# A change to a kernel

A Trainium2 kernel in raw Bass. Each change is traced through the code before it is run; then its result is given, and at the end why.

## The inputs

From the reference program:

~~~python
D_MODEL = 1024
BATCH = 1
SEQ = 512
DEPTH = 1
MEM_LEN = 256
N_HEADS_MLA = 8
QK_NOPE_DIM = 64
QK_ROPE_DIM = 32
QK_HEAD_DIM = QK_NOPE_DIM + QK_ROPE_DIM
V_HEAD_DIM = 64
Q_LORA_RANK = 3 * D_MODEL // 8
KV_LORA_RANK = D_MODEL // 4
MLA_WIDTH = N_HEADS_MLA * V_HEAD_DIM
CONV_WIDTH = D_MODEL // 2
CONV_K = 3
N_HEADS_MEM = 4
MEM_HEAD_DIM = 128
MEM_WIDTH = N_HEADS_MEM * MEM_HEAD_DIM
N_BRANCH = 3
ROPE_BASE = 10000.0
Q_BLOCK = 128
EPS = 1e-6
IN_SIZES = (Q_LORA_RANK, KV_LORA_RANK, QK_ROPE_DIM,
            CONV_WIDTH, CONV_WIDTH, CONV_WIDTH,
            MEM_WIDTH,
            MLA_WIDTH, CONV_WIDTH, MEM_WIDTH,
            N_BRANCH * D_MODEL)
IN_WIDTH = sum(IN_SIZES)
HEAD_DIM = 64
N_FOX_HEADS = 8
N_DIL_HEADS = 8
FOX_WIDTH = N_FOX_HEADS * HEAD_DIM
DIL_WIDTH = N_DIL_HEADS * HEAD_DIM
MIX_WIDTH = FOX_WIDTH + DIL_WIDTH
IN_WIDTH_2 = 3 * FOX_WIDTH + N_FOX_HEADS + 3 * DIL_WIDTH
DILATION_PATTERNS = ((128, 1), (512, 4), (2048, 16))
RMS_EPS = 1e-6
def setup_inputs(seed=0):
    out = dict(first_inputs(seed))
    for name, value in second_inputs(seed + 1).items():
        if name != "x":
            out[name + "_2"] = value
    return out
def setup_inputs(seed=0):
    import zlib
    import numpy as np
    out = dict(_drawn_inputs(seed))
    spreads = {}
    factors = {'q_norm_g': 5.464,
     'kv_norm_g': 4.503,
     'q_head_g': 5.471,
     'k_head_g': 5.435,
     'mem_norm_g': 4.305,
     'mem_q_g': 5.167,
     'mem_k_g': 5.284,
     'conv_b': 3.089,
     'norm1_g_2': 4.041,
     'b_forget_2': 50.408,
     'norm2_g_2': 2.898}
    for name, (base, spread) in spreads.items():
        noise = np.random.default_rng([zlib.crc32(name.encode()), seed]).standard_normal(out[name].shape)
        drawn = base * np.exp(spread * noise) if base else spread * noise
        out[name] = __import__('jax').numpy.asarray(drawn.astype(out[name].dtype))
    for name, factor in factors.items():
        out[name] = (out[name] * factor).astype(out[name].dtype)
    return out
~~~

## The kernel

This version passes the check below. Parts that the changes do not touch are left out, as marked.

~~~python
from contextlib import ExitStack
import numpy as np
import concourse.bass as bass
from concourse import mybir
F32 = mybir.dt.float32
F32R = mybir.dt.float32r
BF16 = mybir.dt.bfloat16
U32 = mybir.dt.uint32
I32 = mybir.dt.int32
ALU = mybir.AluOpType
ACT = mybir.ActivationFunctionType
AX = mybir.AxisListType
P = 128
D = 1024
KD = D // P
T = 512
TB = T // P
MEM = 256
MB = MEM // P
HEADS = 8
QL, KVL = 3, 2
NOPE, ROPE = 64, 32
QKD = NOPE + ROPE
HALF = ROPE // 2
DH = 64
MEM_HEADS = 4
EPS = 1e-6
ATT2 = 16
# ... lines 29 to 38 left out
BIG = 3.0e38
# ... lines 40 to 45 left out
NCOLS = _n
CN = {}
# ... lines 48 to 53 left out
NKEEP = CN["msf"]
LOADS = []
PROJ = []
STEPS = []
TEMPS = {}
POST_OF = []
def build_schedule():
    if STEPS:
        return
    def load(kind, i, n):
        LOADS.append((kind, i, n))
        return len(LOADS) - 1
    def proj(kind, i, loads, temp=False):
        n = len(PROJ)
        PROJ.append((kind, i, loads))
        if temp:
            TEMPS[n] = len(TEMPS)
            POST_OF.append(None)
        STEPS.append(("proj", n))
        return n
    posts = [0]
    def post(kind, i, ns):
# ... lines 76 to 79 left out
    def tile(kind, i, k, m, temp=False):
        return proj(kind, i, [load(kind, i, k * m)], temp)
    def pre_q(h):
        tile("uq", h, QL, QKD)
    def pre_k(h):
        tile("uk", h, KVL, NOPE)
    conv_ns = []
    def conv_part(c):
        conv_ns.append(tile("conv", c, KD, P, True))
# ... lines 89 to 94 stand in the diff
            STEPS.append(("cast",))
    tile("kpe", 0, KD, QKD)
# ... lines 97 to 103 left out
    L = load("uv", 0, KVL * 512)
    for tb in range(TB):
# ... lines 106 to 109 left out
        key = {"qm": "mq", "mk": "mk"}[pairs[n][0]] + str(pairs[n][1]) if n >= 0 else None
# ... lines 111 to 115 left out
    def mem_values():
        STEPS.append(("sq", f"mk{MEM_HEADS - 1}"))
        Ls = [load("mv", c, 1024) for c in range(4)]
        for tb in range(MB):
# ... lines 120 to 170 left out
    def gate(i):
        n = tile("gate", i, KD, P, i < 4)
        if i < 4:
            post("gate", i, [n])
    for h in range(MEM_HEADS):
# ... lines 176 to 182 left out
        for kb in range(MB):
            STEPS.append(("PV", a, kb))
        STEPS.append(("O", a))
        gate(2 * h + 1)
    for i in range(4):
# ... lines 188 to 206 stand in the diff
    qk2(0, 1)
    for qb in range(TB):
        STEPS.append(("S", 12, qb))
    qk2(1, 0)
    STEPS.append(("M", 12))
    for j in range(ATT2):
# ... lines 213 to 226 left out
        STEPS.append(("PV", a, 2))
        between()
# ... lines 229 to 238 stand in the diff
            elif j % 2 == 1 and j // 2 + 2 < 8:
                qk2(j // 2 + 2, 0)
# ... lines 241 to 252 stand in the diff
    if key == "mem":
        return KD, D, MEM
# ... lines 255 to 260 left out
    if key.startswith("mk"):
        return 1, P, MEM
    return 1, QKD, T
def program(nc, t_in, out):
    build_schedule()
    ctx = ExitStack()
# ... lines 267 to 274 stand in the diff
                    return buffer
        low = place("low", 0, [LOW], F32)
        blocks = place("blocks", LOW, [SB - LOW], F32)
        TAIL = LOW + 16384 + 4096
        staged = place("staged", LOW, [16384], F32)
        v_raw = place("v_raw", LOW + 12288, [4, D], F32)
        tail = place("tail", TAIL, [SB - TAIL], F32)
        def region(off, n, k=None, of=None):
            at, base = of or ((low, 0) if off < LOW else (blocks, LOW))
            v = at[:, off - base:off - base + n]
            return v if k is None else v.rearrange("p (k n) -> p k n", k=k)
        xT = region(0, 4096, KD)
        hT = region(4096, 4096, KD)
# ... lines 288 to 291 left out
        o += NCOLS + NCOLS % 2
        msf = region(o, 64).bitcast(BF16)
        mtf = region(o + 64, 64).bitcast(BF16)
        msd = region(o + 128, 256).bitcast(BF16)
        mtd = region(o + 384, 256).bitcast(BF16)
# ... lines 297 to 360 stand in the diff
        AF = rt(8192, 4 * T, 4)
        pq = AF
# ... lines 363 to 381 left out
        assert TAIL + 19856 <= SB
        stage = staged[:, :].rearrange("p (i t) -> p i t", i=P)
        VR = v_raw
# ... lines 385 to 392 stand in the diff
        negid = const[:, CN["negid"]:CN["negid"] + P]
        ones = const[:, CN["ones"]:CN["ones"] + P]
# ... lines 395 to 413 left out
        s_init = sem("buffers_set")
        s_init2 = sem("second_block_buffers_set")
        s_w = [sem(f"weights_in_slot{i}") for i in range(NW)]
        s_proj = sem("projections_done")
        s_evac = sem("projections_evacuated")
        s_post = sem("post_steps_done")
        s_sq = sem("squares_ready")
# ... lines 421 to 426 stand in the diff
        s_tab = sem("rope_tables_done")
        s_rope = sem("rope_steps_done")
        s_S = sem("score_rows_done")
        s_max = sem("row_maxima_done")
        s_T = sem("score_columns_done")
# ... lines 432 to 434 left out
        s_O = sem("head_outputs_done")
# ... lines 436 to 470 left out
        s_hh = sem("h_high_parts")
        s_hl = sem("h_low_parts")
# ... lines 473 to 478 left out
        NORMS = [s[1] for s in STEPS if s[0] == "norm"]
        norm_no = {k: i + 1 for i, k in enumerate(NORMS)}
# ... lines 481 to 484 left out
        pi = {(k, i): n for n, (k, i, _) in enumerate(PROJ)}
# ... lines 486 to 499 left out
        tiles = [s for s in STEPS if s[0] in ("S", "T")]
        tile_no = {s: i for i, s in enumerate(tiles)}
        s_no = {s: i + 1 for i, s in enumerate(x for x in tiles if x[0] == "S")}
        t_no = {s: i + 1 for i, s in enumerate(x for x in tiles if x[0] == "T")}
        pv_no = {s[1:]: i + 1 for i, s in enumerate(x for x in STEPS if x[0] == "PV")}
        cnt_no = {s[1:]: i + 1 for i, s in enumerate(x for x in STEPS if x[0] == "T" and x[1] >= 20)}
        rope_no = {s[1:]: i + 1 for i, s in enumerate(x for x in STEPS if x[0] == "rope")}
        M_no = {s[1]: i + 1 for i, s in enumerate(x for x in STEPS if x[0] == "M")}
        O_no = {s[1]: i + 1 for i, s in enumerate(x for x in STEPS if x[0] == "O")}
        post_no = {s[1:3]: s[4] for s in STEPS if s[0] == "post"}
        last_use = {}
# ... lines 511 to 516 stand in the diff
            return kb * P if a >= 12 else 0
        def at_least(eng, sem, value):
            if not isinstance(value, int) or value > 0:
                eng.wait_ge(sem, value)
# ... lines 521 to 531 left out
        def _(sp):
            sp.dma_start(xT, t_in["xT"]).then_inc(s_x, 16)
            sp.dma_start(cols, t_in["cols"]).then_inc(s_par, 16)
            sp.dma_start(const, t_in["const"][:, 0:NKEEP]).then_inc(s_const, 16)
            def weights(L):
                kind, i, n = LOADS[L]
                if L >= NW:
                    sp.wait_ge(s_proj, last_use[L - NW] + 1)
                sp.dma_start(ring[:, L % NW, 0:n], t_in[kind][i]).then_inc(s_w[L % NW], 16)
            for L in range(len(LOADS)):
                weights(L)
                if L == NW - 1:
# ... lines 544 to 551 stand in the diff
                sp.dma_start(UR[:, slot, :], t_in["uT"][bass.ds(e, 1)].rearrange("s p n -> p (s n)"))\
                    .then_inc(s_u[slot], 16)
            def keep(e, slot):
                sp.wait_ge(s_gelu, e + 1)
                sp.dma_start(kept[bass.ds(e, 1)].rearrange("s p n -> p (s n)"), AF[:, slot, :])\
                    .then_inc(s_kept[slot], 16)
            def tile(e, slot=None):
                slot = e % 4 if slot is None else slot
                keep(e, slot)
                load_u(e + 4, slot)
# ... lines 562 to 565 left out
            sp.wait_ge(s_proj, pi[("wo2", KD - 1)] + 1)
            for e in range(4):
                load_u(e, e)
            for tb in range(TB):
# ... lines 570 to 577 left out
                for u in range(2):
                    sp.wait_ge(s_ge[u], 16 * (tb + 1))
# ... lines 580 to 597 left out
            for u in range(2):
                sp.wait_ge(s_ge[u], T // 8)
            load_group(0, 0)
            load_group(1, 1)
            sp.dma_start(gf, t_in["gf"].to_broadcast([P, D])).then_inc(s_gf, 16)
# ... lines 603 to 609 left out
            for tb in range(TB):
                sp.wait_ge(s_fin, tb + 1)
                sp.dma_start(out[tb * P:(tb + 1) * P, :], xT[:, 2 * tb:2 * tb + 2, :]
                             .rearrange("p k n -> p (k n)")).then_inc(s_out, 16)
            sp.wait_ge(s_out, 16 * TB)
        @block.gpsimd
        def _(pool):
            nc.gpsimd.memset(VA, 1.0).then_inc(s_init, 1)
            pool.wait_ge(s_init, 1)
# ... lines 619 to 642 stand in the diff
                nc.gpsimd.tensor_tensor(U2[:, slot % 2, 1].rearrange("p k e -> p (k e)"), UR[:, slot, :],
                                        U2[:, slot % 2, 0].rearrange("p k e -> p (k e)").bitcast(F32),
                                        ALU.subtract).then_inc(s_ulo, 1)
            def low_v(e, slot):
# ... lines 647 to 652 stand in the diff
            def low_parts(it, last):
                for q in range(4):
# ... lines 655 to 660 left out
        def _(pe):
            mm = nc.tensor.matmul
            def need_aux(i):
                if i >= 2:
                    pe.wait_ge(s_auxfree[i % 2], i // 2)
            def proj(n):
# ... lines 667 to 699 stand in the diff
                elif kind == "uk":
                    pe.wait_ge(s_norm, norm_no["kvl"])
                    last = run(KVL, NOPE, lambda k: lat[:, QL + k, :])
                elif kind == "uv":
                    pe.wait_ge(s_norm, norm_no["kvl"])
                    last = tok(lambda k: lat[:, QL + k, i * P:(i + 1) * P], KVL, KVL)
                elif kind == "mk":
                    pe.wait_ge(s_norm, norm_no["mem"])
                    last = run(KD, P, lambda k: memT[:, k, :], N=MEM)
                elif kind == "mv":
                    pe.wait_ge(s_norm, norm_no["mem"])
                    last = tok(lambda k: memT[:, k, i * P:(i + 1) * P], KD, 2)
# ... lines 712 to 724 stand in the diff
                elif kind == "wo2":
                    def heads(k):
                        if i == 0 and k >= KD - 2:
# ... lines 728 to 737 stand in the diff
                i = auxi[("norm", key)]
                need_aux(i)
                rows = min(width, P)
                for k in range(nk):
# ... lines 742 to 748 left out
            def rope(h, which):
                i = auxi[("rope", h, which)]
                need_aux(i)
                pe.wait_ge(s_norm, norm_no[f"{'qk'[which]}{h}"])
# ... lines 753 to 770 left out
            def S(a, qb):
                q, k, K, _ = operands(a)
# ... lines 773 to 783 left out
                ps = score_bank(("S", a, qb))
                N = (qb + 1) * P if a >= 12 else n_keys(a) * P
# ... lines 786 to 799 left out
            def T_(a, kb):
                q, k, _, K = operands(a)
# ... lines 802 to 804 left out
                ps = score_bank(("T", a, kb))
                c0 = q0(a, kb)
                kk = k[0:K, kb * P:(kb + 1) * P]
# ... lines 808 to 815 left out
            def PV(a, kb):
# ... lines 817 to 824 left out
                nk = n_keys(a)
# ... lines 826 to 902 left out
            def outputs(g, half):
                pe.wait_ge(s_vlo, g * 2 + 2)
                pe.wait_ge(s_alo, g * 2 + 2)
                for u in range(8):
                    tb, dh = u // 2, u % 2
                    at_least(pe, s_ea, g * 8 + (u - 3))
                    for e in (2 * half, 2 * half + 1):
                        for wa, wv in ((0, 0), (0, 1), (1, 0)):
                            last = mm(bank[2 + u % 4][:, :], A2[:, e, wa, tb * P:(tb + 1) * P],
# ... lines 912 to 918 stand in the diff
                lists_out(tb)
                def with_gates(it, _):
# ... lines 921 to 938 left out
        def _(act):
            A = nc.scalar.activation
            chain = [0]
            def link(ins):
                chain[0] += 1
                ins.then_inc(s_rc, 1)
# ... lines 945 to 953 left out
            def evac(n):
                kind, i, _ = PROJ[n]
                act.wait_ge(s_proj, n + 1)
                ps = pj[n % 2]
# ... lines 958 to 980 left out
                elif kind == "uk":
                    if i == 0:
                        act.wait_ge(s_evac, pi[("kpe", 0)] + 1)
                    nc.scalar.copy(km1[NOPE:QKD, i % 2, :], lat[NOPE:QKD, 5, :])
                    nc.scalar.copy(km1[0:NOPE, i % 2, :], ps[0:NOPE, :]).then_inc(s_evac, 1)
                elif kind in ("uv", "v2"):
                    if kind == "uv":
                        act.wait_ge(s_init, 1)
                    if kind == "v2" and i >= TB:
                        act.wait_ge(s_init2, 5)
# ... lines 991 to 993 left out
                    nc.scalar.copy(V[:, i % TB, 1:HEADS:2, DH:P], src[:, 1:HEADS:2, :]).then_inc(s_evac, 1)
                elif kind == "gate":
                    A(memgate[:, i - 4, :], ps[:, :], ACT.Silu).then_inc(s_evac, 1)
                elif kind == "qm":
                    nc.scalar.copy(mq[:, i, :], ps[:, :]).then_inc(s_evac, 1)
                elif kind == "mk":
                    nc.scalar.copy(mkT[:, i, :], ps[:, 0:MEM]).then_inc(s_evac, 1)
                elif kind == "mv":
                    nc.scalar.copy(mv[:, i, :], ps[:, :]).then_inc(s_evac, 1)
                elif kind == "qk2":
                    p, s = i // 2, i % 2
                    if i == 0:
                        act.wait_ge(s_init2, 5)
                    dst = (Q2, K2)[s]
                    scale = (DH ** -0.5, 1.0)[s]
                    for u in range(2):
                        ins = A(dst[0:DH, (2 * p + u) % 4, :], ps[u * DH:(u + 1) * DH, :], ACT.Copy, scale=scale)
                    ins.then_inc(s_evac, 1)
                else:
                    assert kind == "wq"
# ... lines 1014 to 1019 stand in the diff
                    act.wait_ge(s_aux, auxi[("norm", key)] + 1)
                else:
                    act.wait_ge(s_squsd, j + 1 - sum(1 for k in sq0 if sq0[k] + norm_shape(k)[0] - 1 <= j))
            def squares(key):
                nk, width, N = norm_shape(key)
                rows = min(width, P)
                for k in range(nk):
# ... lines 1027 to 1030 left out
                    elif key == "x2":
                        act.wait_ge(s_post, post_no[("res", k)])
# ... lines 1033 to 1036 left out
                    elif key == "ql":
                        act.wait_ge(s_evac, pi[("lat", k)] + 1)
                        src = lat[:, k, :]
                    elif key == "kvl":
                        act.wait_ge(s_evac, pi[("lat", QL + k)] + 1)
# ... lines 1042 to 1045 left out
                    elif key.startswith("mq"):
                        act.wait_ge(s_evac, pi[("qm", int(key[2:]))] + 1)
                        src = mq[:, int(key[2:]), :]
                    elif key.startswith("mk"):
                        act.wait_ge(s_evac, pi[("mk", int(key[2:]))] + 1)
                        src = mkT[:, int(key[2:]), :]
                    else:
                        h = int(key[1:])
                        act.wait_ge(s_evac, pi[("u" + key[0], h)] + 1)
# ... lines 1055 to 1057 left out
                    A(sq[0:rows, j % NQ, 0:N], src, ACT.Square, scale=width ** -0.5).then_inc(s_sq, 1)
            def norm(key):
                nk, width, N = norm_shape(key)
                rows = min(width, P)
                if ("sq", key) not in STEPS:
# ... lines 1063 to 1071 stand in the diff
                act.wait_ge(s_auxfree[i % 2], i // 2 + 1)
                A(r, r, ACT.Exp, scale=-0.5).then_inc(s_rs, 1)
            def rope_tables():
                act.wait_ge(s_cos, 1)
                A(sinT[NOPE:QKD, :], rtmp[NOPE:QKD, :], ACT.Sin).then_inc(s_tab, 1)
                act.wait_ge(s_cos, 2)
                A(cosT[NOPE:QKD, :], cosT[NOPE:QKD, :], ACT.Sin).then_inc(s_tab, 1)
            def M(a):
# ... lines 1080 to 1089 left out
                nc.scalar.copy(dst, ax[i % 2][0:1, :]).then_inc(s_auxfree[i % 2], 1)
            def T_(a, kb):
                act.wait_ge(s_T, t_no[("T", a, kb)])
# ... lines 1093 to 1096 left out
                n = tile_no[("T", a, kb)]
                A(PT[:, kb, c0:T], scb[n % 3][:, c0:T], ACT.Exp, scale=scale).then_inc(s_P, 1)
            def forget(n):
                act.wait_ge(s_fmag, 1)
                link(A(zsm[0:8, 1, :], zsm[0:8, 1, :], ACT.Exp))
                A(zsm[0:8, 1, :], zsm[0:8, 1, :], ACT.Ln, bias=1.0).then_inc(s_fch, 1)
# ... lines 1103 to 1108 stand in the diff
                    norm(s[1])
                elif s[0] == "rope_tables":
# ... lines 1111 to 1115 left out
                elif s[0] == "T":
                    T_(s[1], s[2])
# ... lines 1118 to 1126 stand in the diff
                    if i >= 4:
                        act.wait_ge(s_half, i - 3)
                    nc.scalar.copy(sc[:, i % 4, :], bank[3 + i % 4][:, :]).then_inc(s_qe, 1)
            act.wait_ge(s_hx, 1)
            for b in range(8):
                nc.scalar.copy(xT[:, b, :], bank[b][:, :]).then_inc(s_hxc, 1)
            def high_u(e, slot):
                act.wait_ge(s_u[slot], (e - slot) * 4 + 16)
                at_least(act, s_hid, e - 1)
                nc.scalar.copy(U2[:, slot % 2, 0].rearrange("p k e -> p (k e)"), UR[:, slot, :]).then_inc(s_uhi, 1)
# ... lines 1137 to 1169 left out
            def expert_groups(it, last):
                for q in range(4):
# ... lines 1172 to 1184 left out
                    nc.scalar.copy(A2[:, 2 * half + 1, 0], AF[:, 2 * half + 1, :]).then_inc(s_ahi, 1)
# ... lines 1186 to 1195 left out
        def _(dve):
            V = nc.vector
            chain = [0]
            def link(ins):
                chain[0] += 1
                ins.then_inc(s_d, 1)
                dve.wait_ge(s_d, chain[0])
            ended = {}
            def end(ins, s, name):
                ended[name] = (s, ended.pop(name, (s, 0))[1] + 1)
                ins.then_inc(s, 1)
# ... lines 1207 to 1211 left out
            def norm(key):
                nk, width, N = norm_shape(key)
# ... lines 1214 to 1220 stand in the diff
                    elif key in ("x2", "h2"):
                        dst, src, g = hT[:, k, :], xT[:, k, :], col({"x2": "norm1", "h2": "norm2"}[key], k)
                    elif key == "ql":
                        dst = src = lat[:, k, :]
# ... lines 1225 to 1234 left out
                    elif key.startswith("mk"):
                        dst = src = mkT[:, int(key[2:]), :]
                        g = col("mk")
                    else:
# ... lines 1239 to 1252 stand in the diff
                c3 = float(2 * np.pi - c1 - c2)
                link(V.tensor_copy(ang, pos_i[R, :]))
                link(V.tensor_scalar(ang, ang, col("invf", 0, NOPE, QKD), None, ALU.mult))
                for which, dst in ((0, t1), (1, t2)):
# ... lines 1257 to 1268 left out
            def rope(h, which):
                i = auxi[("rope", h, which)]
                R = slice(NOPE, QKD)
# ... lines 1272 to 1274 left out
                V.tensor_tensor(rtmp[R, :], ax[i % 2][R, :], sinT[R, :], ALU.mult).then_inc(s_auxfree[i % 2], 1)
                link(V.tensor_tensor(x, x, cosT[R, :], ALU.mult))
                end(V.tensor_tensor(x, x, rtmp[R, :], ALU.add), s_rope, "s_rope")
            def S(a, qb):
                n = tile_no[("S", a, qb)]
                dve.wait_ge(s_S, s_no[("S", a, qb)])
                N = (qb + 1) * P if a >= 12 else n_keys(a) * P
# ... lines 1282 to 1293 left out
                    end(V.tensor_tensor(oT[:, a, :], ob[:, :], dtmp, ALU.mult), s_O, "s_O")
# ... lines 1295 to 1301 left out
            def post(kind, i, ns):
# ... lines 1303 to 1335 left out
                else:
# ... lines 1337 to 1340 left out
                    V.scalar_tensor_tensor(z1, z, 0.0, z0, ALU.min, ALU.subtract).then_inc(s_fmag, 1)
# ... lines 1342 to 1346 left out
            def sorted_half(i):
                dve.wait_ge(s_qe, i + 1)
                b = sc[:, i % 4, :].rearrange("p (t k) -> p t k", t=TB)
                for tb in range(TB):
                    ins = V.max(tva[:, tb, i, 0:8], b[:, tb, :])
                link(ins)
                for tb in range(TB):
                    ins = V.max_index(tia[:, tb, i, 0:8], tva[:, tb, i, 0:8], b[:, tb, :])
                link(ins)
                for tb in range(TB):
                    ins = V.match_replace(b[:, tb, :], tva[:, tb, i, 0:8], b[:, tb, :], -BIG)
                link(ins)
                for tb in range(TB):
                    ins = V.max(tva[:, tb, i, 8:16], b[:, tb, :])
                link(ins)
                for tb in range(TB):
                    ins = V.max_index(tia[:, tb, i, 8:16], tva[:, tb, i, 8:16], b[:, tb, :])
                end(ins, s_half, "s_half")
            for s in STEPS:
                if s[0] in ("norm", "rope", "O", "post", "keys"):
# ... lines 1367 to 1372 stand in the diff
                    rope(s[1], s[2])
                elif s[0] == "S":
# ... lines 1375 to 1378 left out
                    O(s[1])
                elif s[0] == "post":
# ... lines 1381 to 1390 stand in the diff
                c4 = cand.rearrange("p (h a b) -> p h a b", h=8, a=16)
                ch = cand.rearrange("p (h n) -> p h n", h=8)
# ... lines 1393 to 1395 left out
                for h in range(8):
                    ins = V.max(cs[:, h, 0:8], ch[:, h, :])
                link(ins)
                for h in range(8):
                    ins = V.max_index(ci[:, h, 0:8], cs[:, h, 0:8], ch[:, h, :])
                link(ins)
                for h in range(8):
                    ins = V.match_replace(ch[:, h, :], cs[:, h, 0:8], ch[:, h, :], -BIG)
                link(ins)
                for h in range(8):
                    ins = V.max(cs[:, h, 8:16], ch[:, h, :])
                link(ins)
                for h in range(8):
                    ins = V.max_index(ci[:, h, 8:16], cs[:, h, 8:16], ch[:, h, :])
# ... lines 1410 to 1413 left out
                V.tensor_tensor(e3, cs, cs[:, :, 0:1].to_broadcast([P, 8, 16]), ALU.subtract).then_inc(s_sm, 1)
# ... lines 1415 to 1433 left out
            def onehots(n, u, t):
                at_least(dve, s_gm[u], n)
                for k in range(4):
                    V.tensor_scalar(ohring[:, u, 0, k, :], iota, lists[:, 0, bass.ds(t + k, 1)],
                                    lists[:, 2, bass.ds(t + k, 1)], ALU.is_equal, ALU.mult)
                    ins = V.tensor_scalar(ohring[:, u, 1, k, :], iota, lists[:, 1, bass.ds(t + k, 1)], None,
# ... lines 1440 to 1477 left out
def _tiles(np_, w, cols_per_tile):
    K, F = w.shape
    t = w.reshape(K // 128, 128, F // cols_per_tile, cols_per_tile).transpose(2, 1, 0, 3)
    return np_.ascontiguousarray(t).reshape(F // cols_per_tile, 128, -1)
def _rows(np_, w, per):
    K, F = w.shape
# ... lines 1484 to 1511 left out
def kernel(**inputs):
# ... lines 1513 to 1518 left out
    at = _np.cumsum([0, 384, 256, 32, 512, 512, 512, 512, 512, 512, 512, 3072])
    part = {k: w[:, at[i]:at[i + 1]] for i, k in enumerate(
        ("ql", "kvl", "kpe", "cb", "cc", "cu", "qm", "ga", "gc", "gm", "r"))}
    tl = lambda x, c=128: _tiles(_np, x, c)
    cv = _np.stack([tl(part[k]) for k in ("cc", "cu", "cb", "gc")], axis=1).reshape(16, 128, -1)
    kpe = _np.concatenate([_np.zeros((1024, 64), w.dtype), part["kpe"]], axis=1)
    ukv = a["w_ukv"][0].reshape(256, 8, 128)
    mkv = a["w_mkv"][0].reshape(1024, 4, 256)
    br = _np.stack([tl(a[k][0]) for k in ("w_br_attn", "w_br_conv", "w_br_mem")], axis=1).reshape(24, 128, -1)
    r = tl(part["r"]).reshape(3, 8, 128, -1).transpose(1, 0, 2, 3).reshape(24, 128, -1)
    w2 = a["w_in_2"][0]
    fq, fk, fv, wf, dq, dk, dv = (w2[:, i:j] for i, j in ((0, 512), (512, 1024), (1024, 1536), (1536, 1544),
                                                          (1544, 2056), (2056, 2568), (2568, 3080)))
    qk2 = _np.concatenate([_np.stack([tl(q), tl(k)], axis=1).reshape(8, 128, -1) for q, k in ((fq, fk), (dq, dk))])
# ... lines 1533 to 1541 left out
        _np.full((128, 1), EPS, _np.float32)], axis=1)
    slopes = 2.0 ** -_np.arange(1, 9, dtype=_np.float32)
    arrays = {
        "xT": a["x"][0].T.reshape(8, 128, 512).transpose(1, 0, 2),
        "memT": a["mem"][0].T.reshape(8, 128, 256).transpose(1, 0, 2),
        "pos": a["positions"], "cols": table, "const": _constants(_np),
        "bias": (slopes[:, None] * _np.arange(512, dtype=_np.float32)[None]).astype(_np.float32),
        "lat": tl(_np.concatenate([part["ql"], part["kvl"]], axis=1)), "kpe": tl(kpe, 96),
        "conv": cv, "gate": _np.concatenate([tl(part["ga"]), tl(part["gm"])]), "qm": tl(part["qm"]),
# ... lines 1551 to 1557 stand in the diff
        "uT": a["peer_u_2"][0].reshape(128, 128, 8, 128).transpose(0, 3, 2, 1).reshape(128, 128, 1024),
        "v": a["peer_v_2"][0].reshape(128, 128, 1024),
# ... lines 1560 to 1569 left out
    res = _run(nc, [feed], core_ids=[0])
    return res.results[0]["out_0"].reshape(1, 512, 1024)
~~~

## The check

Each version is built for the chip and then run in the instruction-level simulator with its race detector on. The run must end, and the outputs must be finite and agree with the reference within bounds. A version can fail by a data race, a semaphore race, a deadlock, NaN or inf, wrong values, a read of memory that it has not written, or a refusal by the build. The simulator fills memory that was never written with NaN and refuses most reads of bytes that still belong to an earlier tile.

## Change 1, to the kernel above

~~~diff
--- before.py
+++ after.py
@@ -89,6 +89,7 @@
         if c % 4 == 3:
             post("conv", c // 4, conv_ns[-4:])
     STEPS.append(("norm", "x"))
+    STEPS.append(("high_h", "x"))
     for i in range(QL + KVL):
         tile("lat", i, KD, P)
         if i == 0:
@@ -188,19 +189,19 @@
         post("mgate", i, [])
     for f in range(KD):
         for b in range(3):
-            L1 = load("rb", 3 * f + b, 12 * P)
-            n1 = proj("r", 3 * f + b, [L1], True)
-            n2 = proj("br", 3 * f + b, [L1], True)
+            n1 = tile("r", 3 * f + b, KD, P, True)
+            n2 = tile("br", 3 * f + b, 4, P, True)
             post("rb", 3 * f + b, [n1, n2])
     for f in range(KD):
         post("res", f, [tile("wo", f, KD, P, True)])
     STEPS.append(("norm", "x2"))
     post("forget", 0, [tile("wf", 0, KD, 8, True)])
+    STEPS.append(("high_h", "x2"))
     for g in range(2):
-        if g == 0:
-            Ls = [load("v2", c, 1024) for c in range(4)]
-            for tb in range(TB):
-                proj("v2", tb, Ls)
+        Ls = [load("v2", 4 * g + c, 1024) for c in range(4)]
+        for tb in range(TB):
+            proj("v2", TB * g + tb, Ls)
+    STEPS.append(("low_h",))
     def qk2(p, s):
         tile("qk2", 2 * p + s, KD, P)
     qk2(0, 0)
@@ -229,10 +230,6 @@
         STEPS.append(("PV", a, 3))
         STEPS.append(("O", a))
         if j + 1 < ATT2:
-            if j == 5:
-                Ls = [load("v2", 4 + c, 1024) for c in range(4)]
-                for tb in range(TB):
-                    proj("v2", TB + tb, Ls)
             STEPS.append(("M", a + 1))
             if j % 2 == 0 and j // 2 + 1 < 8:
                 qk2(j // 2 + 1, 1)
@@ -241,12 +238,13 @@
     for f in range(KD):
         post("res2", f, [tile("wo2", f, KD, P, True)])
     STEPS.append(("norm", "h2"))
-    STEPS.append(("high_h",))
+    STEPS.append(("high_h", "h2"))
     for i in range(2 * PEER_HEADS):
         tile("wq", i, KD, P)
         if i:
             STEPS.append(("keys", i - 1))
     STEPS.append(("keys", 2 * PEER_HEADS - 1))
+SPLIT = ("lat", "kpe", "conv", "gate", "qm", "r", "qk2", "wq")
 def norm_shape(key):
     if key in ("x", "x2", "h2"):
         return KD, D, T
@@ -267,8 +265,9 @@
     with ctx:
         def sem(name):
             return ctx.enter_context(nc.semaphore(name))
-        SB = 52480
-        LOW = 2 * KD * T + NKEEP + NCOLS + NCOLS % 2 + 960 + 3 * T
+        LOW = 2 * KD * T + NKEEP + NCOLS + NCOLS % 2 + 960 + 3 * T + 8
+        HH = LOW + 16384
+        SB = HH + 12288 + 24 * T
         def place(name, off, shape, dt):
             with nc.sbuf_tensor(name + "_before", [P, off], F32) if off else ExitStack():
                 with nc.sbuf_tensor(name, [P] + shape, dt) as buffer:
@@ -297,64 +296,58 @@
         cnt = region(o + 640, 256).bitcast(BF16)
         idb = region(o + 896, 64).bitcast(BF16)
         o += 960
+        mx = region(LOW - 8, 8)
         lists = region(o, 3 * T, 3)
-        o += 3 * T
+        o += 3 * T + 8
         assert o == LOW
         NW = 5
-        ring = region(o, NW * 1536, NW)
-        o += NW * 1536
-        NE = 6
+        ring = region(o, NW * 1024, NW)
+        o += NW * 1024
+        NE = 5
         ebuf = region(o, NE * T, NE)
         o += NE * T
-        NQ = 4
+        NQ = 3
         sq = region(o, NQ * T, NQ)
         o += NQ * T
-        rs = region(o, 2 * T, 2)
-        o += 2 * T
+        rs = region(o, T)
+        o += T
         dtmp = region(o, T)
         o += T
         PT = region(o, 4 * T, 4)
         o += 4 * T
-        VA = region(o, 4096).rearrange("p (t h d) -> p t h d", t=TB, h=HEADS)
-        vA_off = o
-        o += 4096
+        mkT = region(o, 4 * MEM, 4)
+        o += 4 * MEM
+        mrow = region(o, T)
+        o += T
+        Q2 = region(o, 4 * T, 4)
+        rtmp = region(o, T)
+        cosT = region(o + T, T)
+        sinT = region(o + 2 * T, T)
+        qm1 = region(o + 3 * T, 2 * T, 2)
+        mv = region(o + 3 * T, MB * T, MB)
+        o += 5 * T
+        assert o <= HH
+        VA = region(HH + 4096, 4096).rearrange("p (t h d) -> p t h d", t=TB, h=HEADS)
+        o = HH + 12288
         oT = region(o, 12 * T, 12)
         oT_off = o
+        memT = region(o + 8 * T, KD * MEM, KD)
         o += 12 * T
         R1 = o
         lat = region(o, 6 * T, 6)
         o += 6 * T
-        qm1 = region(o, 2 * T, 2)
-        o += 2 * T
         km1 = region(o, 2 * T, 2)
         o += 2 * T
-        rtmp = region(o, T)
-        cosT = region(o + T, T)
-        sinT = region(o + 2 * T, T)
-        o += 3 * T
-        memT = region(o, KD * MEM, KD)
-        o += KD * MEM
-        mkT = region(o, 4 * MEM, 4)
-        o += 4 * MEM
-        mv = region(o, MB * T, MB)
-        o += MB * T
         mq = region(o, 4 * T, 4)
+        K2 = region(o, 4 * T, 4)
         o += 4 * T
-        mrow = region(o, T)
-        o += T
-        mx = region(o, 8)
-        o += 8
         zsm = lists
         memgate = lat[:, 0:4, :]
         cwork = zsm
-        zc = region(o, T + 2)
-        o += T + 2
+        zc = region(LOW - 8 - (T + 2), T + 2)
         assert o <= SB, o
         yT = region(R1, 4096, KD)
-        Q2 = region(R1 + 4096, 4 * T, 4)
-        K2 = region(R1 + 4096 + 4 * T, 4 * T, 4)
-        VB = region(R1 + 8192, 4096).rearrange("p (t h d) -> p t h d", t=TB, h=HEADS)
-        assert R1 + 12288 <= o - (T + 2) - 8 - T
+        VB = region(R1, 4096).rearrange("p (t h d) -> p t h d", t=TB, h=HEADS)
         def rt(off, n, k=None):
             return region(TAIL + off, n, k, (tail, TAIL))
         UR = rt(0, 4 * 1024, 4)
@@ -385,8 +378,10 @@
         U2 = place("u_split", TAIL + 4096, [2, 2, KD, P], F32R)
         V2 = place("v_split", LOW, [4, 2, D], F32R)
         A2 = place("a_split", LOW + 8192, [4, 2, T], F32R)
-        hh = place("h_high", LOW + 16384, [KD, T], F32R)
+        hh = place("h_high", HH, [KD, T], F32R)
         hl = place("h_low", 4096, [KD, T], F32R)
+        def flat(u, part):
+            return U2[:, u % 2, part].rearrange("p k e -> p (k e)")
         craw = region(oT_off, NCONST - NKEEP)
         pos_i = ebuf[:, 0, :].bitcast(I32)
         ident = const[:, CN["ident"]:CN["ident"] + P]
@@ -421,6 +416,8 @@
         s_squsd = sem("squares_used")
         s_aux = sem("aux_bank_written")
         s_auxfree = [sem("aux_bank0_read"), sem("aux_bank1_read")]
+        s_whi = sem("weight_high_parts")
+        s_wlo = sem("weight_low_parts")
         s_hk = sem("normalised_tiles_ready")
         s_rs = sem("reciprocal_roots_done")
         s_norm = sem("norm_steps_done")
@@ -511,6 +508,16 @@
         for n, (_, _, loads) in enumerate(PROJ):
             for L in loads:
                 last_use[L] = n
+        UNITS = [n for n, (kind, _, _) in enumerate(PROJ) if kind in SPLIT]
+        unit = {n: u for u, n in enumerate(UNITS)}
+        split_after = {}
+        for u in range(2, len(UNITS)):
+            n = UNITS[u - 2]
+            L = PROJ[UNITS[u]][2][0]
+            if L >= NW:
+                n = max(n, min(last_use[L - NW] + 1, UNITS[u] - 1))
+            split_after.setdefault(n, []).append(u)
+        H_NO = {"x": 0, "x2": 1, "h2": 2}
         def n_keys(a):
             return MB if HEADS <= a < 12 else TB
         def q0(a, kb):
@@ -544,8 +551,8 @@
                     sp.dma_start(craw, t_in["const"][:, NKEEP:NCONST]).then_inc(s_raw, 16)
                     sp.dma_start(pos_i[NOPE:QKD, :], t_in["pos"].to_broadcast([ROPE, T])).then_inc(s_pos, 16)
                     sp.dma_start(memT, t_in["memT"]).then_inc(s_mem, 16)
-                if LOADS[L][:2] == ("wq", 0):
-                    sp.wait_ge(s_O, len(O_no))
+                if LOADS[L][:2] == ("wq", 3):
+                    sp.wait_ge(s_proj, pi[("wo2", KD - 1)] + 1)
                     sp.dma_start(sk, t_in["sk"]).then_inc(s_sk, 16)
             def load_u(e, slot):
                 at_least(sp, s_ulo, e - 3)
@@ -619,24 +626,55 @@
             nc.gpsimd.memset(km1[QKD:P, :, :], 1.0).then_inc(s_init, 1)
             pool.wait_ge(s_init, 2)
             nc.gpsimd.memset(zc[:, 0:T + 2], 0.0).then_inc(s_init, 1)
-            pool.wait_ge(s_O, 12)
-            nc.gpsimd.memset(Q2[NOPE:QKD, :, :], 0.0).then_inc(s_init2, 1)
-            pool.wait_ge(s_init2, 1)
-            nc.gpsimd.memset(K2[NOPE:QKD, :, :], 0.0).then_inc(s_init2, 1)
-            pool.wait_ge(s_init2, 2)
-            nc.gpsimd.memset(K2[QKD:P, :, :], 1.0).then_inc(s_init2, 1)
-            pool.wait_ge(s_init2, 3)
-            nc.gpsimd.memset(VB, 1.0).then_inc(s_init2, 1)
-            pool.wait_ge(s_init2, 4)
-            nc.gpsimd.memset(Q2[NOPE:NOPE + 1, :, :], 1.0).then_inc(s_init2, 1)
-            for j in range(ATT2):
-                a = 12 + j
+            buffers_set = [0]
+            def low_weights(u):
+                kind, _, loads = PROJ[UNITS[u]]
+                n = KD * (QKD if kind == "kpe" else P)
+                pool.wait_ge(s_whi, u + 1)
+                if u:
+                    pool.wait_ge(s_wlo, u)
+                if buffers_set[0]:
+                    pool.wait_ge(s_init2, buffers_set[0])
+                nc.gpsimd.tensor_tensor(flat(u, 1)[:, 0:n], ring[:, loads[0] % NW, 0:n],
+                                        flat(u, 0)[:, 0:n].bitcast(F32), ALU.subtract).then_inc(s_wlo, 1)
+            def key_bias(j):
                 if j == 0:
                     pool.wait_ge(s_post, post_no[("forget", 0)])
+                    pool.wait_ge(s_init2, 5)
                 if j >= 4:
-                    pool.wait_ge(s_T, t_no[("T", a - 4, TB - 1)])
+                    pool.wait_ge(s_T, t_no[("T", 12 + j - 4, TB - 1)])
                 src = zsm[j:j + 1, 2, :] if j < 8 else t_in["bias"][j - 8:j - 7, :]
                 pool.dma_start(K2[NOPE:NOPE + 1, j % 4, :], src).then_inc(s_kb[j % 4], 16)
+            def second_block_buffers(n, lows):
+                pool.wait_ge(s_wlo, lows)
+                buffers_set[0] = n + 1
+                if n == 0:
+                    pool.wait_ge(s_O, 12)
+                elif n < 5:
+                    pool.wait_ge(s_init2, n)
+                if n == 4:
+                    pool.wait_ge(s_proj, pi[("wo", KD - 1)] + 1)
+                what, value = ((Q2[NOPE:QKD, :, :], 0.0), (K2[NOPE:QKD, :, :], 0.0), (K2[QKD:P, :, :], 1.0),
+                               (Q2[NOPE:NOPE + 1, :, :], 1.0), (VB, 1.0))[n]
+                nc.gpsimd.memset(what, value).then_inc(s_init2, 1)
+            lows = 2
+            for s in STEPS:
+                if s[0] == "high_h" and s[1] == "x":
+                    low_weights(0)
+                    low_weights(1)
+                elif s[0] == "proj":
+                    for u in split_after.get(s[1], []):
+                        low_weights(u)
+                        lows = u + 1
+                elif s[0] == "post" and s[1] == "rb" and 3 <= s[2] < 7:
+                    second_block_buffers(s[2] - 3, lows)
+                elif s[0] == "post" and s[1:3] == ("res", KD - 1):
+                    second_block_buffers(4, lows)
+                elif s[0] == "low_h":
+                    for j in range(4):
+                        key_bias(j)
+                elif s[0] == "T" and 12 <= s[1] < 24 and s[2] == TB - 1:
+                    key_bias(s[1] - 12 + 4)
             pool.wait_ge(s_kb[3], 16 * 4)
             def low_u(e, slot):
                 pool.wait_ge(s_uhi, e + 1)
@@ -647,6 +685,7 @@
                 pool.wait_ge(s_vhi, e + 1)
                 nc.gpsimd.tensor_tensor(V2[:, slot, 1], VR[:, slot, :], V2[:, slot, 0].bitcast(F32),
                                         ALU.subtract).then_inc(s_vlo, 1)
+            pool.wait_ge(s_wlo, len(UNITS))
             low_u(0, 0)
             low_u(1, 1)
             rounds(pool, NS // 4, lambda it, _: [low_u(it * 4 + (u + 2), (u + 2) % 4) for u in range(4)])
@@ -667,33 +706,42 @@
                 kind, i, loads = PROJ[n]
                 if n >= 2:
                     pe.wait_ge(s_evac, n - 1)
-                for L in loads:
-                    pe.wait_ge(s_w[L % NW], 16 * (L // NW + 1))
+                if kind in SPLIT:
+                    pe.wait_ge(s_wlo, unit[n] + 1)
+                else:
+                    for L in loads:
+                        pe.wait_ge(s_w[L % NW], 16 * (L // NW + 1))
                 ps = pj[n % 2]
                 w = ring[:, loads[0] % NW, :]
-                def run(nk, m, rhs, N=T, base=0):
+                def run(nk, m, rhs, N=T):
                     for k in range(nk):
-                        last = mm(ps[0:m, 0:N], w[:, base + k * m:base + (k + 1) * m], rhs(k),
+                        last = mm(ps[0:m, 0:N], w[:, k * m:(k + 1) * m], rhs(k),
                                   start=(k == 0), stop=(k == nk - 1))
                     return last
-                def normalised(phase):
-                    def tile(k):
-                        if k < KD - 1:
-                            pe.wait_ge(s_hk, (KD - 1) * phase + k + 1)
-                        else:
-                            pe.wait_ge(s_norm, norm_no[("x", "x2")[phase]])
-                        return hT[:, k, :]
-                    return tile
+                def split(m):
+                    u = unit[n]
+                    phase = {"lat": 0, "qk2": 1, "wq": 2}.get(kind)
+                    for k in range(KD):
+                        if i == 0 and phase is not None:
+                            pe.wait_ge(s_hl, KD * phase + k + 1)
+                        for part, x in ((0, hh), (0, hl), (1, hh)):
+                            last = mm(ps[0:m, :], flat(u, part)[:, k * m:(k + 1) * m], x[:, k, :],
+                                      start=(k == 0 and part == 0 and x is hh), stop=(k == KD - 1 and part == 1))
+                    return last
+                def normalised(k):
+                    if k < KD - 1:
+                        pe.wait_ge(s_hk, KD - 1 + k + 1)
+                    else:
+                        pe.wait_ge(s_norm, norm_no["x2"])
+                    return hT[:, k, :]
                 def tok(lhs, nk, chunk):
                     for k in range(nk):
                         L = loads[k // chunk]
                         last = mm(ps[:, :], lhs(k), ring[:, L % NW, (k % chunk) * T:(k % chunk + 1) * T],
                                   start=(k == 0), stop=(k == nk - 1))
                     return last
-                if kind in ("lat", "conv", "gate", "qm", "r"):
-                    last = run(KD, P, normalised(0) if (kind, i) == ("lat", 0) else lambda k: hT[:, k, :])
-                elif kind == "kpe":
-                    last = run(KD, QKD, lambda k: hT[:, k, :])
+                if kind in SPLIT:
+                    last = split(QKD if kind == "kpe" else P)
                 elif kind == "uq":
                     pe.wait_ge(s_norm, norm_no["ql"])
                     last = run(QL, QKD, lambda k: lat[:, k, :])
@@ -712,13 +760,12 @@
                 elif kind == "br":
                     b = i % 3
                     pe.wait_ge(s_post, post_no[("mgate", 3)])
-                    last = run(4, P, lambda k: oT[:, 4 * b + k, :], base=KD * P)
+                    last = run(4, P, lambda k: oT[:, 4 * b + k, :])
                 elif kind == "wo":
                     pe.wait_ge(s_post, post_no[("rb", 3 * KD - 1)])
                     last = run(KD, P, lambda k: yT[:, k, :])
-                elif kind in ("qk2", "wf"):
-                    last = run(KD, P if kind == "qk2" else 8,
-                               normalised(1) if kind == "wf" else lambda k: hT[:, k, :])
+                elif kind == "wf":
+                    last = run(KD, 8, normalised)
                 elif kind == "v2":
                     tb = i % TB
                     last = tok(lambda k: hT[:, k, tb * P:(tb + 1) * P], KD, 2)
@@ -728,10 +775,6 @@
                             pe.wait_ge(s_O, len(O_no) - 2 * (KD - 1 - k))
                         return oT[:, k, :]
                     last = run(KD, P, heads)
-                else:
-                    assert kind == "wq"
-                    pe.wait_ge(s_norm, norm_no["h2"])
-                    last = run(KD, P, lambda k: hT[:, k, :])
                 last.then_inc(s_proj, 1)
             def norm(key):
                 nk, width, N = norm_shape(key)
@@ -912,7 +955,6 @@
                                       V2[:, e, wv, dh * T:(dh + 1) * T],
                                       start=(e == 2 * half and wa == wv), stop=(e > 2 * half and wa == 1))
                     last.then_inc(s_eo, 1)
-            pe.wait_ge(s_hl, KD)
             for tb in range(TB):
                 for e in range(START[tb], START[tb] + FREE[tb]):
                     hidden(e, e)
@@ -1014,6 +1056,14 @@
                     if i >= 4:
                         act.wait_ge(s_qs, i - 3)
                     nc.scalar.copy(pq[:, i % 4, :], ps[:, :]).then_inc(s_evac, 1)
+            def high_weights(u):
+                kind, _, loads = PROJ[UNITS[u]]
+                n = KD * (QKD if kind == "kpe" else P)
+                L = loads[0]
+                act.wait_ge(s_w[L % NW], 16 * (L // NW + 1))
+                if u >= 2:
+                    act.wait_ge(s_proj, UNITS[u - 2] + 1)
+                nc.scalar.copy(flat(u, 0)[:, 0:n], ring[:, L % NW, 0:n]).then_inc(s_whi, 1)
             def square_summed(j):
                 key = max((k for k in sq0 if sq0[k] <= j), key=lambda k: sq0[k])
                 if j == sq0[key] + norm_shape(key)[0] - 1:
@@ -1063,9 +1113,9 @@
                     squares(key)
                 i, j = auxi[("norm", key)], norm_no[key]
                 act.wait_ge(s_aux, i + 1)
-                if j > 2:
-                    act.wait_ge(s_norm, j - 2)
-                r = rs[0:rows, j % 2, 0:N]
+                if j > 1:
+                    act.wait_ge(s_norm, j - 1)
+                r = rs[0:rows, 0:N]
                 if key == "x":
                     act.wait_ge(s_par, 16)
                 A(r, ax[i % 2][0:rows, 0:N], ACT.Ln, bias=col("eps", 0, 0, rows)).then_inc(s_auxfree[i % 2], 1)
@@ -1103,6 +1153,8 @@
             for s in STEPS:
                 if s[0] == "proj":
                     evac(s[1])
+                    for u in split_after.get(s[1], []):
+                        high_weights(u)
                 elif s[0] == "sq":
                     squares(s[1])
                 elif s[0] == "norm":
@@ -1118,9 +1170,16 @@
                 elif s[0] == "post" and s[1] == "forget":
                     forget(s[3][0])
                 elif s[0] == "high_h":
-                    act.wait_ge(s_norm, norm_no["h2"])
+                    if s[1] == "x":
+                        high_weights(0)
                     for k in range(KD):
+                        if k < KD - 1:
+                            act.wait_ge(s_hk, (KD - 1) * H_NO[s[1]] + k + 1)
+                        else:
+                            act.wait_ge(s_norm, norm_no[s[1]])
                         nc.scalar.copy(hh[:, k, :], hT[:, k, :]).then_inc(s_hh, 1)
+                    if s[1] == "x":
+                        high_weights(1)
                 elif s[0] == "keys":
                     i = s[1]
                     act.wait_ge(s_qs, i + 1)
@@ -1214,7 +1273,7 @@
                 rows = min(width, P)
                 j = norm_no[key]
                 dve.wait_ge(s_rs, j)
-                r = rs[0:rows, j % 2, 0:N]
+                r = rs[0:rows, 0:N]
                 for k in range(nk):
                     if key == "x":
                         dst, src, g = hT[:, k, :], xT[:, k, :], col("norm", k)
@@ -1239,14 +1298,24 @@
                         dst = src = (qm1 if key[0] == "q" else km1)[0:QKD, int(key[1:]) % 2, :]
                         g = col(key[0] + "h", 0, 0, QKD)
                     ins = V.scalar_tensor_tensor(dst, src, g, r, ALU.mult, ALU.mult)
-                    if key in ("x", "x2") and k < KD - 1:
+                    if key in H_NO and k < KD - 1:
                         ins.then_inc(s_hk, 1)
-                end(ins, s_norm, "s_norm")
+                    if key in ("x", "h2") and k == KD - 1:
+                        end(ins, s_norm, "s_norm")
+                    if key in ("x", "h2") and k > 0:
+                        low_h(H_NO[key], k - 1)
+                if key in ("x", "h2"):
+                    low_h(H_NO[key], KD - 1)
+                else:
+                    end(ins, s_norm, "s_norm")
+            def low_h(phase, k):
+                dve.wait_ge(s_hh, KD * phase + k + 1)
+                V.tensor_tensor(hl[:, k, :], hT[:, k, :], hh[:, k, :].bitcast(F32), ALU.subtract).then_inc(s_hl, 1)
             def rope_tables():
                 R = slice(NOPE, QKD)
                 dve.wait_ge(s_pos, 16)
                 dve.wait_ge(s_cast, 6)
-                ang, kk, t1, t2 = zsm[R, 0, :], zsm[R, 1, :], rtmp[R, :], cosT[R, :]
+                ang, kk, t1, t2 = zsm[R, 0, :], dtmp[R, :], rtmp[R, :], cosT[R, :]
                 magic = 12582912.0
                 c1 = 6.28125
                 c2 = float(np.float32(np.floor((2 * np.pi - c1) * 2 ** 21) / 2 ** 21))
@@ -1367,6 +1436,10 @@
                     settle()
                 if s[0] == "norm":
                     norm(s[1])
+                elif s[0] == "low_h":
+                    dve.wait_ge(s_proj, pi[("v2", 2 * TB - 1)] + 1)
+                    for k in range(KD):
+                        low_h(1, k)
                 elif s[0] == "rope_tables":
                     rope_tables()
                 elif s[0] == "rope":
@@ -1381,10 +1454,6 @@
                     post(s[1], s[2], s[3])
                 elif s[0] == "keys":
                     sorted_half(s[1])
-            for k in range(KD):
-                dve.wait_ge(s_hh, k + 1)
-                dve.wait_ge(s_proj, len(PROJ))
-                V.tensor_tensor(hl[:, k, :], hT[:, k, :], hh[:, k, :].bitcast(F32), ALU.subtract).then_inc(s_hl, 1)
             def retrieve(tb):
                 tv, ti = tva[:, tb], tia[:, tb]
                 tvh = tv.rearrange("p (h w) k -> p h w k", w=2)
@@ -1551,7 +1620,7 @@
         "uq": tl(a["w_uq"][0], 96), "uk": tl(ukv[:, :, :64].reshape(256, 512), 64),
         "uv": _rows(_np, ukv[:, :, 64:].reshape(256, 512), 2),
         "mk": tl(mkv[:, :, :128].reshape(1024, 512)), "mv": _rows(_np, mkv[:, :, 128:].reshape(1024, 512), 2),
-        "rb": _np.concatenate([r, br], axis=2), "wo": tl(a["w_out"][0]),
+        "r": r, "br": br, "wo": tl(a["w_out"][0]),
         "wf": tl(wf, 8), "v2": _np.concatenate([_rows(_np, fv, 2), _rows(_np, dv, 2)]), "qk2": qk2,
         "wo2": tl(a["w_out_2"][0]), "wq": tl(a["peer_wq_2"][0]),
         "sk": a["peer_subkeys_2"][0].reshape(16, 128, 128).transpose(2, 0, 1),
~~~

### Trace

1. Hunks in order.
 - `high_h` steps for x, x2, h2; `rb` load split into `r` and `br`; the second `v2` group moved ahead of attention 2; `low_h` step.
 - `SPLIT` list of kinds.
 - Layout: `LOW` +8, `HH`, `SB`; ring slots 1024, `NE` 5, `NQ` 3, one `rs`; new overlaps for `Q2`, `mv`, `memT`, `K2`, `VB`, `zc`.
 - `hh` moved to `HH`; `flat`; semaphores `s_whi`, `s_wlo`.
 - `UNITS`, `split_after`, `H_NO`.
 - SP: the `sk` load moved to wq 3.
 - Pool: `low_weights`, `key_bias`, `second_block_buffers` in STEPS order.
 - PE: `split`, with the old `s_hl` wait gone.
 - ACT: `high_weights`, `high_h` per phase, one `rs`.
 - DVE: `low_h`; rope scratch in `dtmp`.
 - Host arrays `r`, `br`.

2. Space. The first part from LOW adds 5120+2560+1536+512+512+2048+1024+512+2560 = 16384 words, so `assert o <= HH` holds exactly. After HH+12288 come oT 6144, lat 3072, km1 1024 and mq 2048, which is 12288, so `o == SB`. `TAIL + 19856` is LOW+40336 against SB = LOW+40960. The old layout used 40458 words past LOW inside 52480, so old LOW was at most 12022 and new SB at most 52990 words, or 211960 bytes. The Trainium skill's SBUF page leaves about 208 KiB (212992 bytes). It fits.

3. Where does U2 lie during the projections? It spans HH+8192..HH+12288. VA is HH+4096..HH+8192, hh is HH..HH+4096, and oT starts at HH+12288. No block buffer crosses U2 or hh, so both can live from the start.

4. Is hT still needed after `hl` overwrites it? `hl` is placed at word 4096, exactly hT. In phase x the readers are lat, kpe, conv, gate, qm and r, all in SPLIT. In phase x2, wf and v2 read hT, and `low_h` first waits `s_proj, pi[("v2", 2 * TB - 1)] + 1`; qk2 follows. In h2 only wq reads. Closed.

5. Counts of phase x. DVE writes hT[0] (s_hk 1), writes hT[1], then `low_h(0, 0)` waits s_hh 1. ACT's next step after its norm is `high_h`, which waits s_hk 1 and copies. At k=7, `end` raises s_norm before `low_h(0, 7)`; ACT waits s_norm and raises s_hh to 8. DVE's read of its own hT write is therefore ordered through ACT. PE's lat 0 waits s_hl 1..8. For x2 the values are s_hk 8..14, s_hh 9..16, s_hl 9..16; for h2, s_hk 15..21, s_hh and s_hl 17..24. `phase` in `split` gives 0, 1, 2, so the sums match.

6. Are hh and hl rewritten while PE still reads them? The x2 norm on DVE waits `s_rs`, which ACT raises after an aux sum PE issues after all r projections. The skill's TensorE page says matmuls start and complete in program order. ACT's hh copy waits s_hk from that norm. The same chain holds for h2 after the last qk2.

7. The weight ring of U2. u=0 and u=1 are written in the x step; u=2 is attached to UNITS[0] and waits `s_proj, UNITS[u - 2] + 1`. Pool's low part waits s_whi u+1, so it also follows PE's release, and `s_wlo, u` orders its increments. PE waits s_wlo unit+1, covering both halves. SP reloads a ring slot only after s_proj of its last user, which follows both readers.

8. Can a lookahead block ACT on a load SP cannot issue? Middle trip, r_k: its load is 2k within the run, and L-5 is br_(k-3), last used one projection before r_(k-2). So n = r_(k-2), after which s_proj meets SP's wait. For qk2 0, L-5 is the last load of v2 group 0, so n is v2 4. For the next qk2, min gives UNITS[u]-1, which is qk2 0: slow but satisfiable. For wq 0, L-5 is wo2 3 and n is wo2 4. SP issues in order, so last uses must not decrease; that holds in the printed runs. Whether the `uv` projections have other loads between them is left out.

9. Pool's single queue. Low parts stand at the projection after which ACT makes the high part. `second_block_buffers(0)` at rb 3 waits s_O 12, an earlier step. Buffer 4 waits for the last wo at post res 7, and v2 4's evacuation later needs s_init2 5. `key_bias(j)` at T(a, 3) gives j = 4 for a=12 and 15 for a=23, waiting on that same T. Every wait points back in STEPS. No cycle is seen.

10. Reused second-block memory. Q2 covers rtmp, cosT, sinT and one row of qm1/mv; K2 is mq. Both are filled after all 12 head outputs. VB is yT's bytes, filled after `pi[("wo", KD - 1)] + 1`; its evacuation waits 5. The zero fill of `Q2[NOPE:QKD]` precedes the ones row, with s_init2 waits between. VA's UR loads wait for the last wo2. pq now lies on oT[0:4], but wq evacuations wait for wq projections, after wo2 on PE. The moved `sk` load waits for wo2 7; it follows the wq 3 load, whose own wait is on wo2 6, so keys 0 cannot be cut off.

11. memT is oT[8:12]. Its last readers are mk and mv matmuls; O(8) writes oT 8 after PV(8), which uses mv. craw holds five of the cast tables, 1792 words, below memT at word 4096. Closed.

12. Does `mv`, on the same bytes as qm1, overwrite a live query? mv is written by ACT after its projection, so all earlier PE reads are done. A fault needs mem_values to precede the score columns of head 7; its call is in left-out lines, and nothing printed shows that.

13. zc starts at word 1022 of lists, so its two pad columns are the last but one of zsm[:, 1] and the last of zsm[:, 2]. `kk` moved to dtmp, which keeps rope_tables off them. The conv body using cwork is left out; a full cwork[:, 1] write would spoil the first pad, but no printed line makes one.

14. Smaller rings. NE 5 still holds four conv temps or two rb temps. rs single: ACT waits s_norm j-1, and r is read only before that increment. NQ 3 needs no more than three squares ahead of a PE sum that awaits a later ACT step; those steps are partly left out.

15. Operands. Pool reads ring and U2 in SBUF only; PE gets F32R on both sides; kpe uses 768 words and 96 columns. `start` is true only at k=0, part 0, hh, one group per bank. br loads 512 words and reads w from 0, matching the host split.

16. At the end, ACT reaches `high_u` after the evacuation of the last wq, so PE is off U2; pool waits s_wlo of all units and s_uhi. The dropped PE wait on s_hl is covered by wq 0's waits to 24.

17. Weighing. No fault follows from the printed lines. The riskiest new access is the in-place hl over hT, closed by the v2 wait and the s_hh counts. What remains open is mv over qm1 (a race or wrong values), the zc pads and the square ring. The forecast is a pass with moderate confidence.

Verdict before the run: it passes the check (chance of passing: 66 in 100).

### Result

The version passed the check.

## Why change 1 passed

A near version failed with a data race:

~~~text
RaceCondition: Serialization hazard (Pool instruction with Q7 core 4 writing SBUF partitions 64-79 then Pool instruction with Q7 core 0 writing SBUF partitions 64-79): the earlier instruction is Pool instruction #48 and engine Pool is only synchronized with Pool instructions through #46 when the current instruction issues; two Q7 cores both reading, or both writing, the same 16 SBUF partitions at the same time can corrupt data and hang the Pool engine (seen on trn2 hardware). Make the Pool engine wait for the earlier instruction's completion before it issues the current one.
Earlier instruction:
[cut]
~~~

From that version to this one (the hunks that bear on the fault; one other is left out):

~~~diff
--- before.py
+++ after.py
@@ -627,8 +627,13 @@
             pool.wait_ge(s_init, 2)
             nc.gpsimd.memset(zc[:, 0:T + 2], 0.0).then_inc(s_init, 1)
+            buffers_set = [0]
             def low_weights(u):
                 kind, _, loads = PROJ[UNITS[u]]
                 n = KD * (QKD if kind == "kpe" else P)
                 pool.wait_ge(s_whi, u + 1)
+                if u:
+                    pool.wait_ge(s_wlo, u)
+                if buffers_set[0]:
+                    pool.wait_ge(s_init2, buffers_set[0])
                 nc.gpsimd.tensor_tensor(flat(u, 1)[:, 0:n], ring[:, loads[0] % NW, 0:n],
                                         flat(u, 0)[:, 0:n].bitcast(F32), ALU.subtract).then_inc(s_wlo, 1)
@@ -641,5 +646,7 @@
                 src = zsm[j:j + 1, 2, :] if j < 8 else t_in["bias"][j - 8:j - 7, :]
                 pool.dma_start(K2[NOPE:NOPE + 1, j % 4, :], src).then_inc(s_kb[j % 4], 16)
-            def second_block_buffers(n):
+            def second_block_buffers(n, lows):
+                pool.wait_ge(s_wlo, lows)
+                buffers_set[0] = n + 1
                 if n == 0:
                     pool.wait_ge(s_O, 12)
@@ -651,4 +658,5 @@
                                (Q2[NOPE:NOPE + 1, :, :], 1.0), (VB, 1.0))[n]
                 nc.gpsimd.memset(what, value).then_inc(s_init2, 1)
+            lows = 2
             for s in STEPS:
                 if s[0] == "high_h" and s[1] == "x":
@@ -658,8 +666,9 @@
                     for u in split_after.get(s[1], []):
                         low_weights(u)
+                        lows = u + 1
                 elif s[0] == "post" and s[1] == "rb" and 3 <= s[2] < 7:
-                    second_block_buffers(s[2] - 3)
+                    second_block_buffers(s[2] - 3, lows)
                 elif s[0] == "post" and s[1:3] == ("res", KD - 1):
-                    second_block_buffers(4)
+                    second_block_buffers(4, lows)
                 elif s[0] == "low_h":
                     for j in range(4):
~~~

The place most easily broken is Pool's queue, where 128-partition subtractions meet memsets that start at partition 64. `low_weights` writes `flat(u, 1)` from partition 0, so core 4 serves partitions 64-79. `Q2[NOPE:QKD, :, :]` starts at 64, so core 0 serves them in that memset. Different addresses do not help: the rule, stated by the message, forbids two cores writing the same 16 partitions at once. The Trainium skill's GPSIMD page adds that consecutive Pool instructions are no barrier between cores.

The message, as far as it is printed, names cores and partitions, not code lines. The likely pair is a subtraction (#48) and the first `Q2` memset, whose `s_O` wait does not reach the newest subtraction. "Through #46" fits two units back: `high_weights(u)` waits `s_proj, UNITS[u - 2] + 1`, and PE had waited `s_wlo` for that unit.

Here `pool.wait_ge(s_wlo, lows)` makes every subtraction issued so far finish before the memset, with `lows = u + 1` kept current. The reverse order is held by `pool.wait_ge(s_init2, buffers_set[0])` in `low_weights`; no run of a version lacking that alone is shown. In the earlier passing kernel these memsets stood without subtractions between them, chained by `s_init2`.

On a chip. No chip run of this version is shown, and a pass in the simulator leaves that open.

The trace in hindsight. The pass rests on the space count of step 2 and the count chains of steps 4 to 9, recounted and right: `s_hk` 8..14 and 15..21, `s_hl` to 24, `SB` at most 211960 bytes. The gap is Pool's cores. Step 7 credits `s_wlo, u` only with ordering increments, step 9 checks Pool's waits only for a cycle, and step 15 checks only its memory; none compares start partitions 0 and 64, so the near version's hazard was not considered. Steps 8, 12, 13 and 14 leaned on left-out lines. The pass settles, for the simulator, the doubts on `mv` over `qm1`, the `zc` pads and the three-slot square ring.

To carry over. When a change interleaves Pool compute instructions whose operands start at different partitions, map each one's cores from its start partition and find a completion wait between neighbours in both orders, even where their bytes are disjoint.
